# A change to a kernel

A Trainium2 kernel in raw Bass. Each change is traced through the code before it is run; then its result is given, and at the end why.

## The inputs

From the reference program:

~~~python
D_MODEL = 1024
BATCH = 1
SEQ = 512
DEPTH = 2
GRID_W = 64
CTX_LEN = 256
HEAD_DIM = 64
GQA_Q_HEADS = 8
GQA_KV_HEADS = 2
GQA_GROUP = GQA_Q_HEADS // GQA_KV_HEADS
DIFF_HEADS = 4
DIFF_V_DIM = 2 * HEAD_DIM
CONV_CH = 512
CONV_WIDTH = 31
D_FF = -(-8 * D_MODEL // (3 * 256)) * 256
Q_BLOCK = 128
ROPE_THETA = 10000.0
EPS = 1e-6
ATTN_SCALE = HEAD_DIM ** -0.5
GQA_Q_W = GQA_Q_HEADS * HEAD_DIM
GQA_KV_W = GQA_KV_HEADS * HEAD_DIM
DIFF_QK_W = DIFF_HEADS * 2 * HEAD_DIM
DIFF_V_W = DIFF_HEADS * DIFF_V_DIM
CONV_IN_W = 2 * CONV_CH
IN_WIDTHS = (GQA_Q_W, GQA_KV_W, GQA_KV_W, DIFF_QK_W, DIFF_QK_W, DIFF_V_W, CONV_IN_W)
D_IN = sum(IN_WIDTHS)
IN_OFFSETS = tuple(int(v) for v in np.cumsum(IN_WIDTHS)[:-1])
N_BRANCH = 3
kernel_name = "hybrid_gqa_diffattn_conformer_prefix_dit"
~~~

The reference program's inputs, by name, type and shape:

~~~text
x: float32 [1, 512, 1024]
c: float32 [1, 1024]
ctx: float32 [1, 256, 1024]
c_ctx: float32 [1024]
w_mod: float32 [2, 1024, 6144]
b_mod: float32 [2, 6144]
g_norm1: float32 [2, 1024]
w_in: float32 [2, 1024, 3328]
w_gate: float32 [2, 1024, 3072]
b_gate: float32 [2, 3072]
g_q_gqa: float32 [2, 64]
g_k_gqa: float32 [2, 64]
g_q_diff: float32 [2, 64]
g_k_diff: float32 [2, 64]
lambda_q1: float32 [2, 64]
lambda_k1: float32 [2, 64]
lambda_q2: float32 [2, 64]
lambda_k2: float32 [2, 64]
g_subln: float32 [2, 128]
w_dw: float32 [2, 31, 512]
b_dw: float32 [2, 512]
g_conv_ln: float32 [2, 512]
b_conv_ln: float32 [2, 512]
w_a: float32 [2, 512, 1024]
w_b: float32 [2, 512, 1024]
w_c: float32 [2, 512, 1024]
w_out: float32 [2, 1024, 1024]
g_norm2: float32 [2, 1024]
w_ffn_in: float32 [2, 1024, 5632]
w_ffn_out: float32 [2, 2816, 1024]
~~~

## The kernel

This version passes the check below. Parts that the changes do not touch are left out, as marked.

~~~python
from contextlib import ExitStack, contextmanager
import math
import numpy as np
import concourse.bass as bass
from concourse import mybir
F32 = mybir.dt.float32
F32R = mybir.dt.float32r
ALU = mybir.AluOpType
ACT = mybir.ActivationFunctionType
AX_X = mybir.AxisListType.X
P = 128
D = 1024
KC = D // P
DEPTH = 2
LAT, CTX = 512, 256
TOK = LAT + CTX
# ... lines 17 to 24 left out
UW = PAD + LAT + PAD + CTX + PAD + 1
# ... lines 26 to 35 left out
GROUPS = [(0, 8), (8, 8), (16, 6)]
# ... lines 37 to 40 left out
SH1, SC1, GT1, SH2, SC2, GT2 = range(6)
V_C = 0
V_BMOD = V_C + KC * 2
V_G = V_BMOD + DEPTH * 6 * KC * 2
V_BGATE = V_G + DEPTH * 2 * KC * 2
V_GQK = V_BGATE + DEPTH * 24
V_GSUB = V_GQK + DEPTH * 4
V_BDW = V_GSUB + DEPTH
V_GLN = V_BDW + DEPTH * CC
V_BLN = V_GLN + DEPTH * CC
V_LAM = V_BLN + DEPTH * CC
VECS = V_LAM + DEPTH * 4 * HEAD
K_COS, K_SIN, K_ONES, K_BLOCK, K_ID = 0, LAT, 2 * LAT, 2 * LAT + P, 2 * LAT + 2 * P
CONSTS = 2 * LAT + 3 * P
class Counts:
    def __init__(self, banks):
        self.n, self.loops, self.banks = {}, [], banks
    def at(self, name, off=0):
        v = self.n.get(name, 0) + off
        for i, per in self.loops:
            if per.get(name):
                v = i * per[name] + v
        return v
    def pair(self, name, off=0):
        return self.banks[name][self.n.get(name, 0) + off]
    def step(self, name, k=1):
        self.n[name] = self.n.get(name, 0) + k
    def repeat(self, eng, n, per):
        for i in range(n):
            before = dict(self.n)
            yield i
            for name in set(self.n) | set(per):
                moved = self.n.get(name, 0) - before.get(name, 0)
                assert moved in (0, per.get(name, 0)), (name, moved, per.get(name, 0))
                self.n[name] = before.get(name, 0) + per.get(name, 0)
def weight_tiles():
    w = [KC * P] * (2 * MOD_FIRST)
    for l in range(DEPTH):
# ... lines 79 to 82 left out
        for g, (_, n) in enumerate(GROUPS):
# ... lines 84 to 86 left out
def stream_pieces(a, n):
    if a < LAT < a + n:
        return [(a, LAT - a, 0), (LAT, a + n - LAT, 1)]
    return [(a, n, 0 if a < LAT else 1)]
def build(nc, xT, vecs, consts, wdw, w_mod, w_in, w_gate, w_br, w_out, w_fi, w_fo, out):
    x_next = nc.dram_tensor("x_next", (P, KC, LAT), F32).ap()
    with ExitStack() as ctx:
# ... lines 94 to 96 left out
        def S(name):
            if name not in sems:
                sems[name] = ctx.enter_context(nc.semaphore("s_" + name))
            return sems[name]
        H = sb("H", [P, 2, KC, TOK], F32R)
        RB = sb("RB", [P, 2 * KC * TOK], F32R)
# ... lines 103 to 105 left out
        X = sb("X", [P, KC, TOK], F32)
        M = sb("M", [P, KC * TOK], F32)
        U = sb("U", [P, CC * UW], F32)
        G = sb("G", [P, TOK], F32)
        T = sb("T", [P, TOK], F32)
        R = sb("R", [P, TOK], F32)
        V = sb("V", [P, V_LAM], F32)
        K = sb("K", [P, CONSTS], F32)
        WDW = sb("WDW", [P, DEPTH, CC, 4 * TAPS4], F32)
        MOD = sb("MOD", [P, DEPTH, 6, KC, 2], F32)
        A = sb("A", [P, DEPTH, 2, KC, 2], F32)
        SCX = sb("SCX", [P, 4 * KC + P - 4], F32R)
        NEGLAM = sb("NEGLAM", [P, DEPTH], F32)
        GS = sb("GS", [P, DEPTH], F32)
# ... lines 120 to 125 left out
        cat = lambda t, k, n=TOK: v4(t, k * n, 1, n)[:, 0, :]
        QB = RB[:, 0:4 * TOK].rearrange("p (b s t) -> p b s t", b=2, s=2)
        KB = RB[:, 4 * TOK:8 * TOK].rearrange("p (b s t) -> p b s t", b=2, s=2)
        VB = RB[:, 8 * TOK:12 * TOK].rearrange("p (b s k d) -> p b s k d", b=2, s=2, k=6)
        PT = RB[:, 12 * TOK:16 * TOK].rearrange("p (s k q) -> p s k q", s=2, k=6)
        BR = RB[:, :].rearrange("p (s k t) -> p s k t", s=2, k=KC)
        MOD1 = MOD[:, :, :, :, :].rearrange("p l a k s -> p (l a k s)")
        MM = M[:, 0:KC * TOK].rearrange("p (k t) -> p k t", k=KC)
        PR = M[:, 0:4 * TOK].rearrange("p (n t) -> p n t", n=4)
        XG = M[:, 4 * TOK:6 * TOK].rearrange("p (n t) -> p n t", n=2)
        XS = M[:, 6 * TOK:8 * TOK].rearrange("p (n t) -> p n t", n=2)
# ... lines 137 to 142 left out
        COS, SIN = K[:, K_COS:K_COS + LAT], K[:, K_SIN:K_SIN + LAT]
        ONES, BLOCK, IDENT = (K[:, o:o + P] for o in (K_ONES, K_BLOCK, K_ID))
        ps = lambda n, w: ctx.enter_context(nc.psum_tensor(n, [P, w], F32))
        acc = [ps("acc0", 512), ps("acc1", 512)]
        aux = [ps("aux0", 512), ps("aux1", 512)]
        sco = [ps("sco0", 1024), ps("sco1", 1024)]
        def n_tok(l):
            return TOK if l == 0 else LAT
        def ranges(l, wide):
            if l == 0:
                return [(0, 384), (384, 384)]
            return [(0, LAT), (LAT, CTX)] if wide else [(0, LAT)]
        def blocks(l):
            return [(0, 0), (256, 0)] + ([(LAT, 4)] if l == 0 else [])
# ... lines 157 to 160 left out
        nr = lambda l: len(ranges(l, False))
# ... lines 162 to 164 left out
        def attention_items(l):
            return [(j, i, q, k0) for j in range(HEADS) for i, (q, k0, _) in enumerate(qtiles(l))]
        def next_tiles(l, j):
            wide, slim = ranges(l, True), ranges(l, False)
            return ([("q", slim), ("a", slim)] if j < 4 else
                    [("k", wide), ("q", slim), ("v", wide), ("g", slim)])
# ... lines 171 to 179 left out
        def last_slots(l, j):
            return {name: s for s, ends in enumerate(slot_ends(l, j)) for name, _, last in ends if last}
        def glu_count(l, j):
            pieces = [len(stream_pieces(0, n_tok(k))) for k in range(DEPTH)]
# ... lines 184 to 190 left out
        def per_merge(l, b):
            return with_mod(dict(tile=2, acc=2 * nr(l)), mod_here(l, b=b))
        def per_out(l):
            return dict(tile=2, acc=2 * nr(l))
        def per_ffn(l, g):
            return with_mod(dict(tile=2, acc=2 * nr(l), midh=nr(l), mid_chunks=1, mid_half=nr(l) - 1),
                            mod_here(l, g=g))
        def wait_read(eng, c, kind, *backs):
            for back in backs:
                b, n = c.pair(kind, -back)
                eng.wait_ge(S(f"{kind}_free{b}"), n + 2)
        def conv_width(l):
            return UW - TAPS if l == 0 else LAT
# ... lines 204 to 209 left out
        X1 = X[:, :, :].rearrange("p k t -> p (k t)")
# ... lines 211 to 215 left out
        at = {}
# ... lines 217 to 220 left out
        def _(sp):
            c = Counts(banks)
            def tile(src, n):
                t = c.at("tile")
                s = t % STAGES
                if t >= STAGES:
                    sp.wait_ge(S("w_split"), 2 * (t - STAGES + 1))
                sp.dma_start(STG[:, s, 0:n], src).then_inc(S(f"w_load{s}"), 16)
                c.step("tile")
            sp.dma_start(V[:, :], vecs[:, 0:V_LAM]).then_inc(S("vecs"), 16)
            sp.dma_start(LAMS, vecs[:, V_LAM:VECS]).then_inc(S("lams"), 16)
            sp.dma_start(K[:, :], consts).then_inc(S("consts"), 16)
            sp.dma_start(WDW[:, :, :, 0:TAPS], wdw).then_inc(S("wdw"), 16)
            sp.dma_start(X[:, :, :], xT).then_inc(S("x"), 16)
            for i in c.repeat(sp, MOD_FIRST, dict(tile=2)):
                for q in range(2):
                    tile(w_mod[i, q], KC * P)
# ... lines 238 to 243 stand in the diff
                for b in range(3):
                    for j in c.repeat(sp, KC, per_merge(l, b)):
                        if mod_here(l, b=b):
                            tile(w_mod[j + (MOD_FIRST + b * KC), 0], KC * P)
                        tile(w_gate[l, j + b * KC], KC * P)
                        if mod_here(l, b=b):
                            tile(w_mod[j + (MOD_FIRST + b * KC), 1], KC * P)
                        tile(w_br[l, j + b * KC], CC * P)
                    if b == 2:
                        sp.wait_ge(S("c_split"), CC * (l + 1))
# ... lines 254 to 259 stand in the diff
                        tile(w_out[l, j * 2 + s], KC * P)
                for g, (k0, n) in enumerate(GROUPS):
                    for f in c.repeat(sp, n, per_ffn(l, g)):
                        for s in range(2):
                            if mod_here(l, g=g):
                                tile(w_mod[f + (MOD_GROUPS + (g + 1) * KC), s], KC * P)
                            tile(w_fi[l, f * 2 + (2 * k0 + s)], KC * P)
# ... lines 267 to 280 stand in the diff
            def split(n):
                t = c.at("tile")
                s, g = t % SLOTS, t % STAGES
                for h, (a, w) in enumerate(halves(n)):
                    pool.wait_ge(S("w_hi"), 2 * t + h + 1)
                    nc.gpsimd.tensor_tensor(WLO[:, s, a:a + w], STG[:, g, a:a + w], WHI[:, s, a:a + w].bitcast(F32),
                                            ALU.subtract).then_inc(S("w_split"), 1)
                c.step("tile")
            nc.gpsimd.memset(EC[:, 0:1], EPS).then_inc(S("ec"), 1)
            nc.gpsimd.memset(EC[:, 1:2], HEAD * EPS).then_inc(S("ec"), 1)
# ... lines 291 to 296 left out
            for _ in c.repeat(pool, MOD_FIRST, dict(tile=2)):
                split(KC * P)
                split(KC * P)
            for l in range(DEPTH):
                for _ in range(26):
                    split(KC * P)
                for b in range(3):
                    for _ in c.repeat(pool, KC, per_merge(l, b)):
                        for m in ([KC, KC, KC, CC] if mod_here(l, b=b) else [KC, CC]):
                            split(m * P)
                for _ in c.repeat(pool, 4, per_out(l)):
                    for s in range(2):
                        split(KC * P)
                for g, (k0, n) in enumerate(GROUPS):
                    for _ in c.repeat(pool, n, per_ffn(l, g)):
# ... lines 312 to 316 left out
                    for _ in c.repeat(pool, 4, per_out(l)):
# ... lines 318 to 320 left out
        def _(pe):
# ... lines 322 to 350 left out
            def product(dst, lh, ll, rh, rl, first, last):
                nc.tensor.matmul(dst, lh, rh, start=first, stop=False)
                nc.tensor.matmul(dst, lh, rl, start=False, stop=False)
                return nc.tensor.matmul(dst, ll, rh, start=False, stop=last)
# ... lines 355 to 405 left out
            def turn_mod():
                pe.wait_ge(S("mod_row"), c.at("mod") + 1)
                pe.wait_ge(S("mod_sum"), c.at("mod"))
                pe.sem_inc(S("pe_turn"), 1)
# ... lines 410 to 425 left out
            def scores(l, g, j, q, k0):
# ... lines 427 to 430 left out
                for a, w, o in ([(0, LAT, 0), (LAT, CTX, LAT)] if k0 == 0 else [(LAT, CTX, 0)]):
# ... lines 432 to 462 left out
            def attention(l):
# ... lines 464 to 469 left out
                def slot(j, s):
                    if j + 1 == HEADS:
                        return
                    for _ in range(FILL[l, kind_of(j + 1)][s]):
# ... lines 474 to 478 left out
                    if j + 1 >= 4 and s == ends["k"] + 1:
                        head_sums(1, TOK, (l, j + 1, "ks"), uses("k"))
# ... lines 481 to 508 left out
            def norm(l, k, n):
                c.step("nadd", KC if (l, k) == (0, 0) else KC - 1)
                pe.wait_ge(S("nadd"), c.at("nadd"))
                norm_sums(n, T if (l, k) == (0, 0) else MM[:, 0, :])
            pe.wait_ge(S("consts"), 16)
            pe.wait_ge(S("scx"), 1)
            for _ in c.repeat(pe, MOD_FIRST, dict(tile=2, mod=1)):
# ... lines 516 to 518 left out
            for l in range(DEPTH):
                norm(l, 0, TOK)
                wide, slim = ranges(l, True), ranges(l, False)
# ... lines 522 to 524 left out
                tile(KC, H, slim, name=(l, 0, "q"), between=lambda: head_sums(1, TOK, (l, 0, "ks"), uses("k", wide)))
                tile(KC, H, wide, name=(l, 0, "v"), between=lambda: head_sums(0, n, (l, 0, "qs"), uses("q", slim)))
                tile(KC, H, slim, name=(l, 0, "a"), between=lambda: turn_v((l, 0, "vt"), uses("v", wide)))
                attention(l)
                for b in range(3):
                    for j in range(1):
                        for _ in c.repeat(pe, KC, per_merge(l, b)):
                            if mod_here(l, b=b):
                                mod_half(0)
                            tile(KC, H, slim)
                            if mod_here(l, b=b):
                                mod_half(1)
                            tile(CC, BR[:, :, 4 * (b % 2):4 * (b % 2) + 4, :], slim,
                                 ready=(("bsplit", 8 * l + 4 * b) if b < 2 else ("c_split", CC * l)),
                                 between=turn_mod if mod_here(l, b=b) else None)
                    if b == 1:
                        w = LAT if l == 0 else LAT // 2
# ... lines 542 to 547 left out
                for _ in c.repeat(pe, 4, per_out(l)):
                    for s in range(2):
                        tile(KC, H, slim, ready=("msplit", KC * l))
                norm(l, 1, n)
                for g, (k0, m) in enumerate(GROUPS):
                    for _ in c.repeat(pe, m, per_ffn(l, g)):
                        for s in range(2):
                            if mod_here(l, g=g):
                                mod_half(s)
                            tile(KC, H, slim, ready=(("h_ready", 2 * KC * l + KC) if s == 0 and g == 0 else None),
                                 between=turn_mod if s == 1 and mod_here(l, g=g) else None)
                    for _ in c.repeat(pe, 4, per_out(l)):
                        for s in range(2):
                            tile(m, BR, slim, ready=("mid_chunks", 1 + FC * l + k0) if s == 0 else None)
        @block.scalar
        def _(act):
# ... lines 564 to 575 left out
            def settle():
                act.sem_inc(S("act_turn"), 1)
            def hi():
                t = split.at("tile")
                if t == len(tile_width):
                    return
                s, g, n = t % SLOTS, t % STAGES, tile_width[t]
                act.wait_ge(S(f"w_load{g}"), t // STAGES * 16 + 16)
                if t >= SLOTS:
                    name, value = tile_end[t - SLOTS]
                    act.wait_ge(S(name), value)
                for a, w in halves(n):
                    nc.scalar.activation(WHI[:, s, a:a + w], STG[:, g, a:a + w], ACT.Copy).then_inc(S("w_hi"), 1)
                split.step("tile")
            def fn(dst, src, f, sem=None, **kw):
                ins = nc.scalar.activation(dst, src, f, **kw)
                if sem:
                    ins.then_inc(S(sem), 1)
                return ins
            def exp_set():
                nc.scalar.preload_act_table_set("natural_log_exp_and_others")
# ... lines 597 to 602 left out
            def evac_norm(l, p, use, a, w, g):
                b = take(use)
                gain = V_GQK + 4 * l + g
                fn(XG[:, p, a:a + w], acc[b][:, 0:w], ACT.Identity, scale=V[:, gain:gain + 1], bias=EC[:, 2:3], sem="xgw")
                fn(XS[:, p, a:a + w], acc[b][:, 0:w], ACT.Square, sem=f"acc_free{b}")
            def norm_factor(name, n, is_q):
# ... lines 609 to 611 left out
                for i, (a, w) in enumerate(halves(n)):
                    u = at[name, i]
                    b = take_aux(u)
                    fn(R[:, a:a + w], aux[b][:, 0:w], ACT.Ln, scale=1.0 if is_q else 1.0 / HEAD,
                       bias=EC[:, 1:2] if is_q else EC[:, 0:1], sem=f"aux_free{b}")
                    act.wait_ge(S(f"aux_free{b}"), banks["aux"][u][1] + 2)
                fn(R[:, 0:n], R[:, 0:n], ACT.Exp, scale=-0.5, sem="rs")
            def normed_hi(dst, p, n):
                c.step("y")
                act.wait_ge(S("y"), c.at("y"))
                fn(dst[:, 0, 0:n], XG[:, p, 0:n], ACT.Copy, sem="qhi")
            def evac_copy(dst, use, w, sem=None):
                b = take(use)
                fn(dst, acc[b][:, 0:w], ACT.Copy, sem=f"acc_free{b}")
            def values_hi(name, kv):
                for i in range(2):
                    b = take_aux(at[name, i])
                    fn(VB[:, kv, 0, 3 * i:3 * i + 3, :], v4(aux[b], 0, 3, P), ACT.Copy, sem="vhi")
            def evac_conv_a(l, ch, use, a, w):
# ... lines 631 to 633 left out
                for k, (s, o, m) in enumerate(ps_):
                    fn(U[:, ch * UW + PAD + o:ch * UW + PAD + o + m], acc[b][:, s - a:s - a + m], ACT.Copy,
                       sem=f"acc_free{b}" if k == len(ps_) - 1 else "ua")
            def exp(m, g, k0):
                slot = 2 * (g % 2) + m
                n = TOK if k0 == 0 else CTX
                act.wait_ge(S(f"max{m}"), c.at(f"sc{m}") + 1)
                fn(PR[:, slot, 0:n], sco[m][:, 0:n], ACT.Exp, bias=NM[:, slot:slot + 1], accum_out=L[:, slot:slot + 1], sem="exp" if m else "exp0")
                c.step(f"sc{m}")
            def turned_hi(name, col, k0):
                for i in range(2 if k0 == 0 else 1):
# ... lines 645 to 647 left out
                    fn(PT[:, 0, kk, col:col + P], v4(aux[b], 0, m, P), ACT.Copy, sem="pth")
            def weighted(g, k0):
                slot = 2 * (g % 2) + 1
                n = TOK if k0 == 0 else CTX
                c.step("rl")
                act.wait_ge(S("rl"), c.at("rl"))
                fn(PR[:, slot, 0:n], PR[:, slot, 0:n], ACT.Copy, scale=RLN[:, g % 2:g % 2 + 1], sem="pb")
            def sub_factor(l, g):
# ... lines 656 to 658 left out
                fn(o, aux[b][:, 0:256], ACT.Ln, scale=1.0 / P, bias=EC[:, 0:1], sem=f"aux_free{b}")
                act.wait_ge(S(f"aux_free{b}"), banks["aux"][u][1] + 2)
                fn(o, o, ACT.Exp, scale=-0.5, sem="orr")
            def attention(l):
                items = attention_items(l)
                n = n_tok(l)
                def slot(j, s):
                    if j == HEADS:
                        return
                    ends, last = slot_ends(l, j), last_slots(l, j)
                    gain = 0 if j < 4 else 2
                    if j >= 4 and s == last["k"] + 3:
                        normed_hi(KB[:, kv_buffer(j), :, :], 1, TOK)
                    if s == last["q"] + 3:
                        normed_hi(QB[:, j % 2, :, :], 0, n)
                    rngs = dict(next_tiles(l, j))
                    for t, r, done in ends[s]:
# ... lines 676 to 689 left out
                        else:
                            evac_copy(XS[:, 1, a:a + w], u, w)
                            if done:
                                act.wait_ge(S(f"acc_free{banks['acc'][u][0]}"), banks["acc"][u][1] + 2)
                                fn(XS[:, 1, 0:n], XS[:, 1, 0:n], ACT.Sigmoid, sem="sig")
                                exp_set()
                        if done and (j, t) != (HEADS - 1, "g"):
                            hi()
                    if s == last["q"] + 1:
                        norm_factor((l, j, "qs"), n, True)
                    if j >= 4 and s == last["k"] + 1:
                        norm_factor((l, j, "ks"), TOK, False)
                    if j >= 4 and s == last["v"] + 1:
# ... lines 703 to 705 left out
                for g, (j, i, q, k0) in enumerate(items):
# ... lines 707 to 716 left out
                    if j < 4:
                        b = take(at[l, g, "o"])
                        for m in range(2):
                            rows = slice(m * HEAD, m * HEAD + HEAD)
                            fn(X[rows, j, q:q + P], acc[b][rows, m * P:(m + 1) * P], ACT.Copy,
                               sem=f"acc_free{b}" if m else "oraw")
                    elif i % 2:
                        b = take(at[l, g, "o"])
                        fn(X[:, j, q - P:q + P], acc[b][:, 0:256], ACT.Copy, sem="oraw")
                        fn(OSQ, acc[b][:, 0:256], ACT.Square, sem=f"acc_free{b}")
                    if g and items[g - 1][0] >= 4 and items[g - 1][1] % 2:
                        sub_factor(l, g - 1)
                    slot(j + 1, 2 * i + 1)
                sub_factor(l, g)
                c.n.update((k, at["attention", l][k]) for k in ("acc", "aux"))
            def mod_row():
                act.wait_ge(S("mod_turned"), c.at("mod") + 1)
                act.wait_ge(S("mod_full"), c.at("modt", 2) + 1)
# ... lines 735 to 747 stand in the diff
                    act.wait_ge(S(f"acc_free{b}"), c.pair("acc", -1)[1] + 2)
                fn(R[:, 0:n], R[:, 0:n], ACT.Exp, scale=-0.5, sem="nrs")
                for j in range(KC):
                    c.step("ntm")
                    act.wait_ge(S("ntm"), c.at("ntm"))
                    for a, w, s in stream_pieces(0, n):
                        sh = MOD[:, l, SH1 if k == 0 else SH2, j, s:s + 1]
                        fn(MM[:, j, a:a + w], MM[:, j, a:a + w], ACT.Identity, scale=A[:, l, k, j, s:s + 1], bias=sh, sem="naf")
                        c.step("naf")
                    act.wait_ge(S("naf"), c.at("naf"))
                    fn(H[:, 0, j, 0:n], MM[:, j, 0:n], ACT.Copy, sem="nhi")
            act.sem_inc(S("acc_free0"), 1)
            act.sem_inc(S("acc_free1"), 1)
            act.sem_inc(S("aux_free0"), 1)
            act.sem_inc(S("aux_free1"), 1)
            act.wait_ge(S("vecs"), 16)
            act.wait_ge(S("ec"), 3)
            act.sem_inc(S("mod_row"), 1)
            act.sem_inc(S("acc_full"), 1)
            act.sem_inc(S("mod_full"), 1)
            act.sem_inc(S("mod_turned"), 1)
            fn(SC[:, :, :], v4(V, V_C, KC, 2), ACT.Silu, sem="silu_c")
            act.wait_ge(S("silu_c"), 1)
            act.wait_ge(S("scx_zero"), 1)
            fn(SCX4[:, :, 0:2], SC[:, :, :], ACT.Copy, sem="scx_hi")
            exp_set()
            c.step("lam", 2)
            act.wait_ge(S("lam"), 4)
            fn(LM[:, 8:12], LM[:, 0:4], ACT.Exp, sem="lam_exp")
            act.wait_ge(S("x"), 16)
            for _ in range(SLOTS - 1):
                hi()
            for i in c.repeat(act, MOD_FIRST, dict(tile=2, mod=1, modt=2)):
                hi()
                fn(MM[:, i, :], X[:, i, :], ACT.Square, sem="nsq")
                hi()
                mod_row()
# ... lines 785 to 792 stand in the diff
                for r, (a, w) in enumerate(wide):
                    evac_norm(l, 1, at[(l, 0, "k"), r], a, w, 1)
                hi()
                for r, (a, w) in enumerate(slim):
                    evac_norm(l, 0, at[(l, 0, "q"), r], a, w, 0)
                norm_factor((l, 0, "ks"), TOK, False)
                normed_hi(KB[:, 0, :, :], 1, TOK)
                hi()
                act.wait_ge(S("qk"), qk_count(l, 0) - 1)
                for r, (a, w) in enumerate(wide):
                    evac_copy(XG[:, 1, a:a + w], at[(l, 0, "v"), r], w)
                norm_factor((l, 0, "qs"), n, True)
                normed_hi(QB[:, 0, :, :], 0, n)
                hi()
                values_hi((l, 0, "vt"), 0)
                for r, (a, w) in enumerate(slim):
# ... lines 809 to 815 stand in the diff
                    fn(BR[:, 0, k, 0:n], X[:, k, 0:n], ACT.Copy, sem="bhi")
                for b in range(3):
                    if b == 0:
                        act.wait_ge(S("bsplit"), 8 * (l + 1))
                        for ch in range(CC):
                            fn(XC(l, ch), U[:, 0:conv_width(l)], ACT.Identity, scale=EC[:, 2:3],
                               bias=V[:, V_BDW + CC * l + ch:V_BDW + CC * l + ch + 1], sem="cbias")
                    for j in c.repeat(act, KC, per_merge_act(l, b)):
                        mods = mod_here(l, b=b)
                        if mods:
                            hi()
                            hi()
                        else:
                            hi()
                        for i, (a, w) in enumerate(slim):
# ... lines 831 to 834 left out
                            fn(G[:, a:a + w], acc[b_][:, 0:w], ACT.Sigmoid,
                               bias=V[:, bass.ds(j + (V_BGATE + 24 * l + 8 * b), 1)], sem=f"acc_free{b_}")
                            if mods and i == 0:
                                hi()
                        if mods:
                            hi()
                            mod_row()
                        else:
                            hi()
                        c.step("acc", nr(l))
                    if b == 1:
                        w0 = conv_width(l)
                        exp_set()
                        c.step("acc", 2)
                        for ch in range(CC):
                            c.step("lcen")
                            act.wait_ge(S("lcen"), c.at("lcen"))
                            fn(US(l, ch), XC(l, ch), ACT.Square, sem="lsq")
                        for a, w in conv_halves(l):
                            b_ = wait_acc()
                            fn(U[:, UW + a:UW + a + w], acc[b_][:, 0:w], ACT.Ln, scale=1.0 / CONV_CH, bias=EC[:, 0:1], sem=f"acc_free{b_}")
                            act.wait_ge(S(f"acc_free{b_}"), c.pair("acc", -1)[1] + 2)
                        fn(U[:, UW:UW + w0], U[:, UW:UW + w0], ACT.Exp, scale=-0.5, sem="lrs")
                        for ch in range(CC):
                            o = CC * l + ch
                            c.step("lnx")
                            act.wait_ge(S("lnx"), c.at("lnx"))
                            fn(XC(l, ch), XC(l, ch), ACT.Silu, scale=V[:, V_GLN + o:V_GLN + o + 1], bias=V[:, V_BLN + o:V_BLN + o + 1], sem="lsw")
                            c.step("lsw")
                            act.wait_ge(S("lsw"), c.at("lsw"))
                            for s, o, m in conv_pieces(0, n):
                                fn(BR[:, 0, ch, s:s + m], X1[:, ch * XW + o:ch * XW + o + m], ACT.Copy, sem="chi")
                c.step("mdone", 1)
# ... lines 868 to 879 stand in the diff
                        mods = mod_here(l, g=g)
                        hi()
                        if mods:
                            hi()
                        for i, (a, w) in enumerate(slim):
                            bb, m_ = c.pair("acc", -1 if l else -2)
                            act.wait_ge(S(f"acc_free{bb}"), m_ + 2)
                            b_ = wait_acc()
                            fn(G[:, a:a + w], acc[b_][:, 0:w], ACT.Silu, sem=f"acc_free{b_}")
                            if mods and i == 0:
                                hi()
                        if mods:
                            hi()
                            mod_row()
                        else:
                            hi()
                        for i, (a, w) in enumerate(slim):
                            c.step("acc")
# ... lines 898 to 908 stand in the diff
            def wait_acc():
                b, n = c.pair("acc")
                dve.wait_ge(S("acc_full"), c.at("acc") + 2)
                c.step("acc")
                return b
            def own(name, ins, k=1):
                ins.then_inc(S(name), 1)
                c.step(name)
                dve.wait_ge(S(name), c.at(name))
            def tt(dst, a, b, op):
                return nc.vector.tensor_tensor(dst, a, b, op)
            def rope(p, uses):
# ... lines 921 to 925 left out
                own("rope", nc.vector.stream_shuffle(G[:, 0:LAT], XG[:, p, 0:LAT], [(k + 16) % 32 for k in range(32)]))
                tt(G[:, 0:LAT], G[:, 0:LAT], SIN, ALU.mult).then_inc(S("rope"), 1)
                tt(XG[:, p, 0:LAT], XG[:, p, 0:LAT], COS, ALU.mult).then_inc(S("rope"), 1)
                c.step("rope", 2)
                dve.wait_ge(S("rope"), c.at("rope"))
                tt(XG[:, p, 0:LAT], XG[:, p, 0:LAT], G[:, 0:LAT], ALU.add).then_inc(S("rope2"), 1)
                c.step("rope2")
            def normed(p, n):
# ... lines 934 to 936 left out
                tt(XG[:, p, 0:n], XG[:, p, 0:n], R[:, 0:n], ALU.mult).then_inc(S("y"), 1)
                c.step("y")
            def normed_lo(dst, p, n):
                c.step("qhi")
                dve.wait_ge(S("qhi"), c.at("qhi"))
                tt(dst[:, 1, 0:n], XG[:, p, 0:n], dst[:, 0, 0:n].bitcast(F32), ALU.subtract).then_inc(S("qk"), 1)
            def values_lo(name, kv):
                for i in range(2):
                    b, _ = banks["aux"][at[name, i]]
                    c.step("vhi")
                    dve.wait_ge(S("vhi"), c.at("vhi"))
                    tt(VB[:, kv, 1, 3 * i:3 * i + 3, :], v4(aux[b], 0, 3, P), VB[:, kv, 0, 3 * i:3 * i + 3, :].bitcast(F32),
                       ALU.subtract).then_inc(S(f"aux_free{b}"), 1)
            def maximum(m, g, k0):
                slot = 2 * (g % 2) + m
                n = TOK if k0 == 0 else CTX
# ... lines 953 to 955 left out
            def turned_lo(name, col, k0):
                for i in range(2 if k0 == 0 else 1):
                    b, _ = banks["aux"][at[name, i]]
# ... lines 959 to 962 left out
                    tt(PT[:, 1, kk, col:col + P], v4(aux[b], 0, m, P), PT[:, 0, kk, col:col + P].bitcast(F32),
                       ALU.subtract).then_inc(S(f"aux_free{b}"), 1)
            def gqa_probs(g, k0):
                n = TOK if k0 == 0 else CTX
                for m in range(2):
                    s = 2 * (g % 2) + m
                    dve.wait_ge(S("exp" if m else "exp0"), c.at("sc0"))
                    own("recip", nc.vector.reciprocal(RL[:, s:s + 1], L[:, s:s + 1]))
                    nc.vector.tensor_scalar(PR[:, s, 0:n], PR[:, s, 0:n], RL[:, s:s + 1], None, ALU.mult).then_inc(S("pn"), 1)
            def diff_factors(l, g):
                s = 2 * (g % 2)
                dve.wait_ge(S("exp"), c.at("sc1"))
                own("recip", nc.vector.reciprocal(RL[:, s:s + 2], L[:, s:s + 2]))
                tt(RLN[:, g % 2:g % 2 + 1], RL[:, s + 1:s + 2], NEGLAM[:, l:l + 1], ALU.mult).then_inc(S("rl"), 1)
            def diff_probs(g, k0):
                s = 2 * (g % 2)
                n = TOK if k0 == 0 else CTX
                c.step("pb")
                dve.wait_ge(S("pb"), c.at("pb"))
                nc.vector.scalar_tensor_tensor(PR[:, s, 0:n], PR[:, s, 0:n], RL[:, s:s + 1], PR[:, s + 1, 0:n],
                                               ALU.mult, ALU.add).then_inc(S("pn"), 1)
            def sub_norm(l, g, j, q):
                c.step("orr")
                dve.wait_ge(S("orr"), c.at("orr"))
                o = X[:, j, q - P:q + P]
                nc.vector.scalar_tensor_tensor(o, o, GS[:, l:l + 1], ORS[:, g // 2 % 2, :], ALU.mult, ALU.mult).then_inc(S("od"), 1)
            def gate_conv(l, ch):
                c.step("sig")
                dve.wait_ge(S("sig"), c.at("sig"))
                for s, o, m in conv_pieces(0, n_tok(l)):
                    u = U[:, ch * UW + PAD + o:ch * UW + PAD + o + m]
                    tt(u, u, XS[:, 1, s:s + m], ALU.mult).then_inc(S("glu"), 1)
            def attention(l):
                items = attention_items(l)
                n = n_tok(l)
                def slot(j, s):
                    if j == HEADS:
                        return
                    last = last_slots(l, j)
                    uses = lambda t: [at[(l, j, t), r] for r in range(len(dict(next_tiles(l, j))[t]))]
                    if j >= 4 and s == last["k"] + 1:
                        rope(1, uses("k"))
                    if s == last["q"] + 1:
                        rope(0, uses("q"))
                    if j >= 4 and s == last["k"] + 2:
                        normed(1, TOK)
                    if s == last["q"] + 2:
                        normed(0, n)
                    if j >= 4 and s == last["k"] + 3:
                        normed_lo(KB[:, kv_buffer(j), :, :], 1, TOK)
                    if s == last["q"] + 3:
                        normed_lo(QB[:, j % 2, :, :], 0, n)
                    if j >= 4 and s == last["v"] + 1:
                        values_lo((l, j, "vt"), kv_buffer(j))
                    if j >= 4 and s == last["g"]:
# ... lines 1018 to 1042 left out
            def mod_group(g):
                c.step("mod")
                dve.wait_ge(S("mod_turned"), c.at("mod") + 1)
                dst = MOD1[:, bass.ds(g * 4, 4)].rearrange("p (k s) -> p k s", s=2)
                src = v4(sco[1], 0, 2, 4)
                bias = V[:, bass.ds(g * 4 + V_BMOD, 4)].rearrange("p (k s) -> p k s", s=2)
                tt(dst, src[:, :, 0:2], bias, ALU.add).then_inc(S("mod_part"), 1)
                dve.wait_ge(S("mod_part"), c.at("mod"))
                tt(dst, src[:, :, 2:4], dst, ALU.add).then_inc(S("mod_sum"), 1)
            def norm(l, k, n):
                dve.wait_ge(S("mod_sum"), c.at("mod") + 1)
                nc.vector.scalar_tensor_tensor(
                    A[:, l, k, :, :], MOD[:, l, SC1 if k == 0 else SC2, :, :], 1.0,
# ... lines 1056 to 1065 stand in the diff
                    c.step("nhi")
                    dve.wait_ge(S("nhi"), c.at("nhi"))
                    tt(H[:, 1, j, 0:n], MM[:, j, 0:n], H[:, 0, j, 0:n].bitcast(F32), ALU.subtract).then_inc(S("h_ready"), 1)
                for j in range(KC):
                    tt(MM[:, j, 0:n], X[:, j, 0:n], R[:, 0:n], ALU.mult).then_inc(S("ntm"), 1)
                    if j >= 2:
# ... lines 1072 to 1077 stand in the diff
                    ps_ = stream_pieces(a, w)
                    for k, (s, m, st) in enumerate(ps_):
                        nc.vector.scalar_tensor_tensor(
                            X[:, j, s:s + m], acc[b][:, s - a:s - a + m], MOD[:, l, part, j, st:st + 1],
                            X[:, j, s:s + m], ALU.mult, ALU.add).then_inc(S(f"acc_free{b}" if k == len(ps_) - 1 else "xpart"), 1)
            def all_evacuated():
                for back in (1, 2):
                    b, n = c.pair("acc", -back)
                    dve.wait_ge(S(f"acc_free{b}"), n + 2)
            for name in ("madd", "mod_sum", "mid_chunks", "mid_half"):
                dve.sem_inc(S(name), 1)
# ... lines 1089 to 1094 left out
            tt(SCX4[:, :, 2:4], SC[:, :, :], SCX4[:, :, 0:2].bitcast(F32), ALU.subtract).then_inc(S("scx"), 1)
            for l in range(DEPTH):
                for m in range(2):
                    o = (l * 4 + m * 2) * HEAD
                    tt(G[:, (2 * l + m) * HEAD:(2 * l + m + 1) * HEAD], LAMS[:, o:o + HEAD], LAMS[:, o + HEAD:o + 2 * HEAD], ALU.mult).then_inc(S("lam_mul"), 1)
            dve.wait_ge(S("lam_mul"), 4)
            for i in range(4):
                nc.vector.tensor_reduce(LM[:, i:i + 1], G[:, i * HEAD:(i + 1) * HEAD], AX_X, ALU.add).then_inc(S("lam"), 1)
            dve.wait_ge(S("lam_exp"), 1)
            for l in range(DEPTH):
                init = 0.8 - 0.6 * math.exp(-0.3 * l)
                tt(LM[:, 12 + l:13 + l], LM[:, 9 + 2 * l:10 + 2 * l], LM[:, 8 + 2 * l:9 + 2 * l], ALU.subtract).then_inc(S("lam_sub"), 1)
                dve.wait_ge(S("lam_sub"), l + 1)
                nc.vector.tensor_scalar(NEGLAM[:, l:l + 1], LM[:, 12 + l:13 + l], -init, None, ALU.add).then_inc(S("lam_neg"), 1)
# ... lines 1109 to 1111 left out
            for i in c.repeat(dve, MOD_FIRST, dict(mod=1, nsq=1, nadd=1)):
                c.step("nsq")
                dve.wait_ge(S("nsq"), c.at("nsq"))
                own("nadd", tt(T[:, :], T[:, :], MM[:, i, :], ALU.add))
                mod_group(i)
            for l in range(DEPTH):
                wide, slim = ranges(l, True), ranges(l, False)
                n = n_tok(l)
                norm(l, 0, TOK)
                rope(1, [at[(l, 0, "k"), r] for r in range(len(wide))])
                normed(1, TOK)
                normed_lo(KB[:, 0, :, :], 1, TOK)
                rope(0, [at[(l, 0, "q"), r] for r in range(len(slim))])
# ... lines 1125 to 1128 left out
                for k in range(KC):
                    c.step("bhi")
                    dve.wait_ge(S("bhi"), c.at("bhi"))
                    tt(BR[:, 1, k, 0:n], X[:, k, 0:n], BR[:, 0, k, 0:n].bitcast(F32), ALU.subtract).then_inc(S("bsplit"), 1)
                def merge(b, j):
                    c.step("acc", nr(l))
                    for a, w in slim:
                        wait_read(dve, c, "acc", nr(l))
                        b_ = wait_acc()
                        if b == 0:
                            tt(MM[:, j, a:a + w], G[:, a:a + w], acc[b_][:, 0:w], ALU.mult).then_inc(S(f"acc_free{b_}"), 1)
                        else:
                            dve.wait_ge(S("madd"), c.at("madd") + 1)
                            tt(T[:, a:a + w], G[:, a:a + w], acc[b_][:, 0:w], ALU.mult).then_inc(S(f"acc_free{b_}"), 1)
                            dve.wait_ge(S(f"acc_free{b_}"), c.pair("acc", -1)[1] + 2)
                            tt(MM[:, j, a:a + w], MM[:, j, a:a + w], T[:, a:a + w], ALU.add).then_inc(S("madd"), 1)
# ... lines 1145 to 1148 left out
                for b in range(2):
                    pr = dict(per_merge(l, b), madd=nr(l) if b else 0, tap=TAPS4)
                    for c2 in c.repeat(dve, 2, {k: 4 * v for k, v in pr.items()}):
                        for q in c.repeat(dve, 4, pr):
                            for t in range(TAPS4):
# ... lines 1154 to 1156 left out
                                own("tap", nc.vector.scalar_tensor_tensor(o, u, wt, o, ALU.mult, ALU.add))
# ... lines 1158 to 1161 left out
                tt(sum_, XC(l, 0), XC(l, 1), ALU.add).then_inc(S("lad"), 1)
                c.step("lad")
                for ch in (2, 3):
                    dve.wait_ge(S("lad"), c.at("lad"))
                    tt(sum_, sum_, XC(l, ch), ALU.add).then_inc(S("lad" if ch == 2 else "lsum"), 1)
                    if ch == 2:
                        c.step("lad")
                for i, (a, w) in enumerate(conv_halves(l)):
                    b_ = wait_acc()
                    for ch in range(CC):
                        o = X1[:, ch * XW + a:ch * XW + a + w]
                        ins = nc.vector.scalar_tensor_tensor(o, acc[b_][:, 0:w], -1.0 / CONV_CH, o, ALU.mult, ALU.add)
                        ins.then_inc(S(f"acc_free{b_}") if ch == CC - 1 else S("lc0"), 1)
                    dve.wait_ge(S(f"acc_free{b_}"), c.pair("acc", -1)[1] + 2)
                for ch in range(CC):
                    dve.sem_inc(S("lcen"), 1)
                c.step("acc", 2)
                for ch in range(1, CC):
                    dve.wait_ge(S("lsq"), CC * l + ch + 1)
                    ins = tt(US(l, 0), US(l, 0), US(l, ch), ALU.add)
                    if ch < CC - 1:
                        own("lad", ins)
# ... lines 1184 to 1186 left out
                for ch in range(CC):
                    tt(XC(l, ch), XC(l, ch), U[:, UW:UW + w0], ALU.mult).then_inc(S("lnx"), 1)
                for ch in range(CC):
                    for s, o, m in conv_pieces(0, n):
                        c.step("chi")
                        dve.wait_ge(S("chi"), c.at("chi"))
                        last = s + m == n
                        tt(BR[:, 1, ch, s:s + m], X1[:, ch * XW + o:ch * XW + o + m],
                           BR[:, 0, ch, s:s + m].bitcast(F32), ALU.subtract).then_inc(S("c_split" if last else "clo"), 1)
                if l == 0:
                    dve.wait_ge(S("c_split"), CC * (l + 1))
                    nc.vector.memset(U[:, :], 0.0).then_inc(S("u_zero"), 1)
                for j in c.repeat(dve, KC, dict(per_merge(l, 2), madd=nr(l))):
                    if mod_here(l, b=2):
                        mod_group(j + (MOD_FIRST + 2 * KC))
                    merge(2, j)
                dve.wait_ge(S("madd"), c.at("madd") + 1)
                dve.sem_inc(S("mdone"), 1)
                for k in range(KC):
                    c.step("mhi")
# ... lines 1207 to 1217 stand in the diff
                        if mod_here(l, g=g):
                            mod_group(f + (MOD_GROUPS + (g + 1) * KC))
                        c.step("acc", nr(l))
                        for i, (a, w) in enumerate(slim):
                            wait_read(dve, c, "acc", nr(l))
                            b_ = wait_acc()
                            name = "mid_chunks" if i == len(slim) - 1 else "mid_half"
                            dve.wait_ge(S(name), c.at(name) + 1)
                            tt(T[:, a:a + w], G[:, a:a + w], acc[b_][:, 0:w], ALU.mult).then_inc(S(f"acc_free{b_}"), 1)
                            c.step("midh")
                            dve.wait_ge(S("midh"), c.at("midh"))
# ... lines 1229 to 1237 stand in the diff
    import concourse.bacc as _bacc
    from concourse.bass_utils import run_bass_kernel_spmd as _run
    a = {k: np.asarray(v) for k, v in inputs.items()}
    f32 = np.float32
    def chunks(v):
        return np.moveaxis(v.reshape(v.shape[:-1] + (-1, P)), -1, 0)
    def tiles(w):
        l, k, n = w.shape
        return np.ascontiguousarray(w.reshape(l, k // P, P, n // P, P).transpose(0, 3, 2, 1, 4).reshape(l, n // P, P, k))
# ... lines 1247 to 1256 left out
    w_fi = np.ascontiguousarray(np.stack([fi[:, :FC], fi[:, FC:]], axis=2).reshape(DEPTH, 2 * FC, P, D))
    w_mod = np.ascontiguousarray(a["w_mod"].reshape(DEPTH, 2, 4, P, MOD_GROUPS, MOD_GROUP).transpose(0, 4, 1, 3, 2, 5)
                                 .reshape(DEPTH * MOD_GROUPS, 2, P, D))
    x_all = np.concatenate([a["x"][0], a["ctx"][0]], axis=0)
    xT = np.ascontiguousarray(x_all.T.reshape(KC, P, TOK).transpose(1, 0, 2))
    two = lambda v: np.repeat(v[..., None], 2, axis=-1).reshape(P, -1)
# ... lines 1263 to 1277 left out
    wdw = np.ascontiguousarray(a["w_dw"].reshape(DEPTH, TAPS, CC, P).transpose(3, 0, 2, 1))
    row = np.repeat(np.arange(LAT // GRID_W, dtype=f32), GRID_W)
    col = np.tile(np.arange(GRID_W, dtype=f32), LAT // GRID_W)
# ... lines 1281 to 1290 left out
    ins = {k: nc.dram_tensor("in_" + k, v.shape, F32, kind="ExternalInput").ap() for k, v in arrays.items()}
    out = nc.dram_tensor("out_x", (P, KC, LAT), F32, kind="ExternalOutput").ap()
# ... lines 1293 to 1295 left out
    return np.ascontiguousarray(y.transpose(1, 0, 2).reshape(D, LAT).T).reshape(1, LAT, D)
~~~

## The check

Each version is built for the chip and then run in the instruction-level simulator with its race detector on. The run must end, and the outputs must be finite and agree with the reference within bounds. A version can fail by a data race, a semaphore race, a deadlock, NaN or inf, wrong values, a read of memory that it has not written, or a refusal by the build. The simulator fills memory that was never written with NaN and refuses most reads of bytes that still belong to an earlier tile.

## Change 1, to the kernel above

~~~diff
--- before.py
+++ after.py
@@ -238,6 +238,9 @@
             for l in range(DEPTH):
                 for t in [0, 2, 1, 3, *range(4, 10)]:
                     tile(w_in[l, t], KC * P)
+                    if l and t == 3:
+                        sp.wait_ge(S("x_done"), l)
+                        sp.dma_start(x_next, X[:, :, 0:LAT]).then_inc(S("saved"), 16)
                 for h in range(4):
                     for t in (1, 0, 2, 3):
                         tile(w_in[l, 10 + 4 * h + t], KC * P)
@@ -254,6 +257,7 @@
                         if l == 0:
                             sp.dma_start(X[:, :, :], xT).then_inc(S("x"), 16)
                         else:
+                            sp.wait_ge(S("saved"), 16)
                             sp.dma_start(X[:, :, 0:LAT], x_next).then_inc(S("x"), 16)
                 for j in c.repeat(sp, 4, per_out(l)):
                     for s in range(2):
@@ -267,14 +271,9 @@
                     for j in c.repeat(sp, 4, per_out(l)):
                         for s in range(2):
                             tile(w_fo[l, j * 2 + s][:, k0 * P:(k0 + n) * P], n * P)
-                sp.wait_ge(S("x_done"), l + 1)
-                if l == 0:
-                    sp.dma_start(x_next, X[:, :, 0:LAT]).then_inc(S("saved"), 16)
-                    sp.wait_ge(S("saved"), 16)
-                    sp.sem_inc(S("x_saved"), 1)
-                else:
-                    sp.dma_start(out, X[:, :, 0:LAT]).then_inc(S("stored"), 16)
-                    sp.wait_ge(S("stored"), 16)
+            sp.wait_ge(S("x_done"), DEPTH)
+            sp.dma_start(out, X[:, :, 0:LAT]).then_inc(S("stored"), 16)
+            sp.wait_ge(S("stored"), 16)
         @block.gpsimd
         def _(pool):
             c = Counts(banks)
@@ -735,13 +734,14 @@
                 fn(MROW, sco[0][0:4, 0:MOD_GROUP], ACT.Copy, sem="mod_row")
                 c.step("mod")
                 c.step("modt", 2)
+            def square(l, j, n):
+                wait_read(act, c, "acc", *range(1, nr(l) + 1))
+                fn(MM[:, j, 0:n], X[:, j, 0:n], ACT.Square, sem="nsq")
             def per_merge_act(l, b):
                 return dict(per_merge(l, b), modt=2 * mod_here(l, b=b))
             def norm(l, k, n):
-                exp_set()
                 if (l, k) != (0, 0):
-                    for j in range(KC):
-                        fn(MM[:, j, 0:n], X[:, j, 0:n], ACT.Square, sem="nsq")
+                    square(l, KC - 1, n)
                 for i, (a, w) in enumerate(halves(n)):
                     b = wait_acc()
                     fn(R[:, a:a + w], acc[b][:, 0:w], ACT.Ln, scale=1.0 / D, bias=EC[:, 0:1], sem=f"acc_free{b}")
@@ -785,8 +785,6 @@
             for l in range(DEPTH):
                 wide, slim = ranges(l, True), ranges(l, False)
                 n = n_tok(l)
-                if l:
-                    act.wait_ge(S("x_done"), l)
                 norm(l, 0, TOK)
                 hi()
                 act.wait_ge(S("glu"), glu_count(l, 0))
@@ -809,7 +807,7 @@
                     evac_conv_a(l, 0, at[(l, 0, "a"), r], a, w)
                 hi()
                 if l:
-                    act.wait_ge(S("x_saved"), l)
+                    act.wait_ge(S("saved"), 16)
                 attention(l)
                 act.wait_ge(S("od"), 4 * nb(0) * (l > 0) + 4 * nb(l))
                 for k in range(KC):
@@ -868,12 +866,12 @@
                 act.wait_ge(S("mdone"), c.at("mdone"))
                 for k in range(KC):
                     fn(H[:, 0, k, 0:n], MM[:, k, 0:n], ACT.Copy, sem="mhi")
-                for _ in c.repeat(act, 4, per_out(l)):
-                    for s in range(2):
-                        hi()
-                        c.step("acc", nr(l))
-                c.step("xres", 1)
-                act.wait_ge(S("xres"), c.at("xres"))
+                exp_set()
+                for j in range(KC):
+                    hi()
+                    if j:
+                        square(l, j - 1, n)
+                    c.step("acc", nr(l))
                 norm(l, 1, n)
                 for g, (k0, m) in enumerate(GROUPS):
                     for f in c.repeat(act, m, dict(per_ffn(l, g), modt=2 * mod_here(l, g=g))):
@@ -898,11 +896,14 @@
                             wait_read(act, c, "acc", 1)
                             settle()
                             fn(BR[:, 0, f, a:a + w], T[:, a:a + w], ACT.Copy, sem="midh")
-                    last = l == DEPTH - 1 and g == len(GROUPS) - 1
-                    for _ in c.repeat(act, 4, per_out(l)):
-                        for s in range(2):
-                            hi()
-                            c.step("acc", nr(l))
+                    squares = l < DEPTH - 1 and g == len(GROUPS) - 1
+                    if squares:
+                        exp_set()
+                    for j in range(KC):
+                        hi()
+                        if squares and j:
+                            square(l, j - 1, TOK)
+                        c.step("acc", nr(l))
         @block.vector
         def _(dve):
             c = Counts(banks)
@@ -1056,10 +1057,7 @@
                     v4(V, V_G + (2 * l + k) * KC * 2, KC, 2), ALU.add, ALU.mult).then_inc(S("mod_gain"), 1)
                 c.step("acc", 2)
                 if (l, k) != (0, 0):
-                    for j in range(1, KC):
-                        dve.wait_ge(S("nsq"), c.at("nsq", j + 1))
-                        own("nadd", tt(MM[:, 0, 0:n], MM[:, 0, 0:n], MM[:, j, 0:n], ALU.add))
-                    c.step("nsq", KC)
+                    add_square(KC - 1, n)
                 c.step("nrs")
                 dve.wait_ge(S("nrs"), c.at("nrs"))
                 def lo(j):
@@ -1072,6 +1070,11 @@
                         lo(j - 2)
                 lo(KC - 2)
                 lo(KC - 1)
+            def add_square(j, n):
+                c.step("nsq")
+                dve.wait_ge(S("nsq"), c.at("nsq"))
+                if j:
+                    own("nadd", tt(MM[:, 0, 0:n], MM[:, 0, 0:n], MM[:, j, 0:n], ALU.add))
             def residual(l, j, rngs, part, final=None):
                 for a, w in rngs:
                     b = wait_acc()
@@ -1207,11 +1210,11 @@
                     dve.wait_ge(S("mhi"), c.at("mhi"))
                     tt(H[:, 1, k, 0:n], MM[:, k, 0:n], H[:, 0, k, 0:n].bitcast(F32), ALU.subtract).then_inc(S("msplit"), 1)
                 dve.wait_ge(S("x"), 16 * (l + 2))
-                for j in c.repeat(dve, 4, per_out(l)):
-                    for s in range(2):
-                        residual(l, j * 2 + s, slim, GT1)
+                for j in range(KC):
+                    residual(l, j, slim, GT1)
+                    if j:
+                        add_square(j - 1, n)
                 all_evacuated()
-                dve.sem_inc(S("xres"), 1)
                 norm(l, 1, n)
                 for g, (k0, m) in enumerate(GROUPS):
                     for f in c.repeat(dve, m, per_ffn(l, g)):
@@ -1229,9 +1232,10 @@
                             ins = tt(BR[:, 1, f, a:a + w], T[:, a:a + w], BR[:, 0, f, a:a + w].bitcast(F32), ALU.subtract)
                             ins.then_inc(S(name), 1)
                             c.step(name)
-                    for j in c.repeat(dve, 4, per_out(l)):
-                        for s in range(2):
-                            residual(l, j * 2 + s, slim, GT2)
+                    for j in range(KC):
+                        residual(l, j, slim, GT2)
+                        if j and l < DEPTH - 1 and g == len(GROUPS) - 1:
+                            add_square(j - 1, TOK)
                     all_evacuated()
                 dve.sem_inc(S("x_done"), 1)
 def kernel(**inputs):
~~~

### Trace

1. Hunks in order.
 - SP, layer 1: after `w_in` tile t=3, a wait on `x_done` and DMA X→`x_next`, semaphore `saved`.
 - SP, b==2: a `saved` wait before X is reloaded.
 - SP, layer end: the save and `x_saved` increment go; the `out` DMA follows the loop.
 - ACT: new `square`, which reads X[:, j], writes MM[:, j] and increments `nsq`; `norm` keeps only square 7 and loses `exp_set`.
 - ACT, layer start: the `x_done` wait goes.
 - ACT, before attention: `x_saved` becomes `saved`.
 - ACT, out and last down projection: squares inside the tile loop; `xres` and `repeat` go.
 - DVE: `add_square` leaves `norm` and joins the residual loops; the `xres` increment goes.

2. Does `square` wait for the right residual? In iteration j, before `c.step("acc", nr(l))`, the ACT counter is base + nr·j. For l=0, backs 1 and 2 name the two uses of tile j-1. Trip j=1 gives base+1 and base+0, the residuals of chunk 0; j=4 names chunk 3; j=7 names chunk 6. After the loop the counter is base+16, so `norm(0, 1, n)` names chunk 7. For l=1, one range and one back. The value `n + 2` is the one `all_evacuated` uses for a freed use.

3. Is `norm(1, 0, TOK)` short of a wait? It calls `square(1, 7, TOK)`, and `nr(1)` is 1, while the residual before it belongs to layer 0 with two ranges. Only use base+15, columns 384 to 768, is awaited. Columns 0 to 384 were written by an earlier DVE instruction. The Trainium skill's PSUM page gives VectorE a strict FIFO queue, and the VectorE page says the next operation does not start until the pipe empties, though the DRAIN alone does not make an unwaited read safe. Here the reader waits on the later instruction's completion increment, attached to the instruction itself. The same rule covers the `xpart` piece, columns 384 to 512. Between those two writes DVE has no read of the first, so the visibility warning has no subject here. The access holds by FIFO completion.

4. Does square j-1 overwrite live MM? In the out projection MM[:, j-1] was read by ACT for `mhi` and by DVE for `msplit`. Every `msplit` precedes the residuals on DVE, and the square waits on a residual's `acc_free`. In the last FFN group MM holds normed values, last read by `lo(...)` in DVE's earlier `norm`. PE's read of MM[:, 0] precedes `nrs`, since ACT waits for its sums before making R. FFN intermediates use T, G and BR, not MM. MM spans all of M, and layer 0's first norm fills MM while `mod_row` runs, so MROW cannot share M safely there either. Closed.

5. Counts on DVE. For j=1 to 7, `add_square(j - 1, n)` steps `nsq` seven times; `norm` makes it eight. ACT also produces eight: 0 to 6 in the loop, 7 in `norm`. `add_square(0)` adds nothing, so `nadd` moves 7, and PE's `c.step("nadd", KC ... else KC - 1)` expects 7. Each add is `own`, so accumulation in MM[:, 0] waits for the previous write. MM[:, 0] is written by square 0, whose `nsq` is awaited before the first add.
 `add_square` is defined after `norm` in DVE's body but before any call. The removed `repeat` also advanced `tile` on ACT and DVE, but `hi` reads `split.at("tile")`, a separate counter; `acc` still moves 8·nr.

6. Can ACT, DVE and PE now form a cycle? DVE order is res0, res1, add0, res2, add1, up to res7, add6, then add7 in `norm`. ACT iteration j does hi, then square j-1. The hi waits for the end of PE tile j-1, if the lookahead is SLOTS-1 as the initial `range(SLOTS - 1)` sets it. PE tile j-1 needs the banks from res(j-2), which on DVE follows add(j-4), satisfied by square j-4 in iteration j-3. Square j-1 waits for res(j-1), which follows add(j-3), satisfied in iteration j-2. At the end square 7 needs res7, behind add5 only. Every edge goes backwards.

7. Can the SP wait close a cycle through weights? DVE's `x_done` now follows add6, so it needs square 6, which stands behind ACT's hi of iteration 7. That hi handles tile N0+SLOTS-2, N0 being layer 1's first tile. SP used to stop before N0; now it loads four tiles, t = 0, 2, 1, 3, first. The cycle would need SLOTS-2 > 3. SLOTS is in left-out lines, but space bounds it. Per partition: H and RB 49,152 each, X and M 24,576 each, U about 13,000, G/T/R 9,216, K 5,632, V/WDW/MOD/A/SCX about 4,100, so about 179,400 bytes before scratch. Of the about 208 KiB the Trainium skill calls usable in SBUF, some 33,400 remain. Each slot costs 4,096 twice, WHI and WLO, and STG needs at least 4,096. SLOTS is therefore at most 3, and even the full 224 KiB allows no more than 5. Four preloaded tiles suffice.
 Could SP stick on its fourth tile? It waits for the split of N0+3-STAGES, at the latest N0+2. ACT reaches hi of that tile after norm or its next evacuations, all before `act.wait_ge(S("saved"), 16)`. Five hi calls stand there, and none depends on the save's completion. Closed.

8. Is `x_next` safe? X is stable from `x_done` until attention writes it; before attention ACT waits for `saved` 16, the full count of the only DMA on that semaphore. The skill's DMA page makes the full 16 the sign that all data has landed. SP waits for the same count before reading `x_next` back, and b==2 of layer 1 comes after the save. At layer 0 X is reloaded from `xT`. DVE's norm meanwhile only reads X. The final `out` DMA waits for `x_done` 2.
 No printed wait on `x_saved` or `xres` remains. Some DVE and PE lines are left out, so none can be ruled out there; the printed lines show no such wait.

9. Activation tables. The first norm has the preamble's `exp_set()`, followed only by Exp, Square and Copy. Both square loops have `exp_set()` before them, after the Sigmoid or Silu users. Ln and Exp in norm follow without a set change. The loops are plain Python `range(KC)`, so `j` is a legal static index for X, MOD and MM.

10. Weighing. No fault follows from the printed code. The riskiest new access is `square(1, 7, TOK)` reading X columns 0 to 384 with one awaited use; it is closed by the ordered DVE residuals and the `acc_free` increment on the last. Next is the SP wait, closed by four tiles loaded ahead of it. The forecast is a pass, with small doubt from left-out waits.

Verdict before the run: it passes the check (chance of passing: 86 in 100).

### Result

The version passed the check. It also gave the right result on a Trainium2 chip.

## Why change 1 passed

A near version deadlocked:

~~~text
DeadlockException: Deadlock detected!
simulate(): machine quiescent with 18 timeline(s) still parked — deadlock:
  core 0 I-13117: parked on SemWait { wait: SyncWait { sync_type: semaphore, id: 126, ant_name: Some("s_nadd"), wait_mode: sem_ge_imm, wait_value: Some(22), wait_reg: None }, receive_overhead_ns: 12 }
  core 0 I-1853: parked on SemWait { wait: SyncWait { sync_type: semaphore, id: 119, ant_name: Some("s_w_hi"), wait_mode: sem_ge_imm, wait_value: Some(493), wait_reg: None }, receive_overhead_ns: 35 }
[cut]
~~~

From that version to this one:

~~~diff
--- before.py
+++ after.py
@@ -239,4 +239,7 @@
                 for t in [0, 2, 1, 3, *range(4, 10)]:
                     tile(w_in[l, t], KC * P)
+                    if l and t == 3:
+                        sp.wait_ge(S("x_done"), l)
+                        sp.dma_start(x_next, X[:, :, 0:LAT]).then_inc(S("saved"), 16)
                 for h in range(4):
                     for t in (1, 0, 2, 3):
@@ -255,4 +258,5 @@
                             sp.dma_start(X[:, :, :], xT).then_inc(S("x"), 16)
                         else:
+                            sp.wait_ge(S("saved"), 16)
                             sp.dma_start(X[:, :, 0:LAT], x_next).then_inc(S("x"), 16)
                 for j in c.repeat(sp, 4, per_out(l)):
@@ -268,12 +272,7 @@
                         for s in range(2):
                             tile(w_fo[l, j * 2 + s][:, k0 * P:(k0 + n) * P], n * P)
-                sp.wait_ge(S("x_done"), l + 1)
-                if l == 0:
-                    sp.dma_start(x_next, X[:, :, 0:LAT]).then_inc(S("saved"), 16)
-                    sp.wait_ge(S("saved"), 16)
-                    sp.sem_inc(S("x_saved"), 1)
-                else:
-                    sp.dma_start(out, X[:, :, 0:LAT]).then_inc(S("stored"), 16)
-                    sp.wait_ge(S("stored"), 16)
+            sp.wait_ge(S("x_done"), DEPTH)
+            sp.dma_start(out, X[:, :, 0:LAT]).then_inc(S("stored"), 16)
+            sp.wait_ge(S("stored"), 16)
         @block.gpsimd
         def _(pool):
@@ -809,5 +808,5 @@
                 hi()
                 if l:
-                    act.wait_ge(S("x_saved"), l)
+                    act.wait_ge(S("saved"), 16)
                 attention(l)
                 act.wait_ge(S("od"), 4 * nb(0) * (l > 0) + 4 * nb(l))
~~~

The delicate place is SP's stop at `sp.wait_ge(S("x_done"), l)`. DVE increments `x_done` only after `add_square(6)`, which waits for ACT's square 6, and that square stands behind the last `hi()` of the down projection. That `hi()` already splits a tile of layer 1. The line `if l and t == 3:` keeps it right, because four layer 1 tiles are loaded before SP stops.

The near version keeps the squares in the loops, but SP reaches `sp.wait_ge(S("x_done"), l + 1)` at the end of layer 0, before any layer 1 tile.

Its message fits. PE's `nadd` target is 8 + 7 + 7 = 22, the first norm of layer 1. Pool's wait `2 * t + h + 1` = 493 gives t = 246, h = 0. Layer 0 has 166 ordinary tiles, counting the 16 of the first modulation loop, and 80 further modulation tiles if all fall in layer 0 (`mod_here` is left out). Tile 246 is then layer 1's first.

ACT likely sits in `hi()` on `w_load`, SP on `x_done` and DVE on `nsq`; the cut message does not show these three. The deciding rule comes from the code: each engine's program runs in order, so a wait holds everything behind it.

The trace in hindsight. The forecast was right. Step 7 decided it: it names the cycle that the near version met and the four tiles that avoid it.

Step 3 is thinner than it sounds: "The access holds by FIFO completion" omits the VectorE page's qualification that a next operation that is not held starts earlier. The passing chip run shows a right result but states no completion order.

Step 7 rests on left-out declarations, taking WHI, WLO and STG as separate buffers. Its sum, recounted, leaves about 33,400 bytes, so three slots at most. Step 6 rests on the guessed lookahead.

The simulator result settles step 8's doubt about left-out waits on `x_saved` or `xres`: none blocks the run.

To carry over. When squares or similar work move into a loop that also prefetches the next layer's weights, trace whether the loader's stop waits, through another engine, on work queued behind a prefetch of a tile not yet loaded, and count the tiles loaded before that stop.
